# A change to a kernel

A Trainium2 kernel in Tile. Each change is traced through the code before it is run; then its result is given, and at the end why.

## The inputs

From the reference program:

~~~python
D_MODEL = 1024
BATCH = 1
SEQ = 512
DEPTH = 1
D_RNN = 1536
RNN_BLOCKS = 12
RNN_BLOCK = D_RNN // RNN_BLOCKS
RG_C = 8.0
CONV_K = 4
DN_HEADS = 8
DN_DK = 128
DN_DV = 128
DN_QK = DN_HEADS * DN_DK
DN_V = DN_HEADS * DN_DV
DN_QKV = 2 * DN_QK + DN_V
CHUNK = 64
D_FF = ((8 * D_MODEL + 3 * 256 - 1) // (3 * 256)) * 256
EPS = 1e-6
N_BA = 4 * DN_HEADS
N_GATES = 2 * D_MODEL
SPLIT_IDX = [D_RNN, 2 * D_RNN, 2 * D_RNN + DN_QKV, 2 * D_RNN + DN_QKV + DN_V,
             2 * D_RNN + DN_QKV + DN_V + N_BA]
N_IN = 2 * D_RNN + DN_QKV + DN_V + N_BA + N_GATES
kernel_name = "hybrid_rglru_gdn_parallel_encoder"
_drawn_inputs = setup_inputs
def setup_inputs(seed: int = 0) -> dict:
    key = jax.random.key(seed)
    ks = jax.random.split(key, 24)
    f32 = jnp.float32
    nrm = lambda k, shape, s: jax.random.normal(k, shape, f32) * s
    lam_u = jax.random.uniform(ks[9], (DEPTH, 2, D_RNN), f32, 0.9, 0.999) ** (1.0 / RG_C)
    dt = jnp.exp(jax.random.uniform(ks[14], (DEPTH, 2, DN_HEADS), f32, math.log(1e-3), math.log(1e-1)))
    return {
        "x": jax.random.normal(ks[0], (BATCH, SEQ, D_MODEL), f32),
        "mix_norm": 1.0 + nrm(ks[1], (DEPTH, D_MODEL), 0.02),
        "w_in": nrm(ks[2], (DEPTH, D_MODEL, N_IN), D_MODEL ** -0.5),
        "rg_conv_w": nrm(ks[3], (DEPTH, CONV_K, D_RNN), CONV_K ** -0.5),
        "rg_conv_b": nrm(ks[4], (DEPTH, D_RNN), 0.01),
        "rg_wa": nrm(ks[5], (DEPTH, 2, RNN_BLOCKS, RNN_BLOCK, RNN_BLOCK), RNN_BLOCK ** -0.5),
        "rg_ba": nrm(ks[6], (DEPTH, 2, D_RNN), 0.01),
        "rg_wx": nrm(ks[7], (DEPTH, 2, RNN_BLOCKS, RNN_BLOCK, RNN_BLOCK), RNN_BLOCK ** -0.5),
        "rg_bx": nrm(ks[8], (DEPTH, 2, D_RNN), 0.01),
        "rg_lambda": jnp.log(lam_u) - jnp.log1p(-lam_u),
        "w_rnn_proj": nrm(ks[10], (DEPTH, D_RNN, D_MODEL), D_RNN ** -0.5),
        "dn_conv_w": nrm(ks[11], (DEPTH, CONV_K, DN_QKV), CONV_K ** -0.5),
        "dn_a_log": jnp.log(jax.random.uniform(ks[12], (DEPTH, 2, DN_HEADS), f32, 1.0, 16.0)),
        "dn_dt_bias": jnp.log(jnp.expm1(dt)),
        "dn_norm": 1.0 + nrm(ks[13], (DEPTH, DN_DV), 0.02),
        "w_dn_proj": nrm(ks[15], (DEPTH, DN_V, D_MODEL), DN_V ** -0.5),
        "w_out": nrm(ks[16], (DEPTH, D_MODEL, D_MODEL), D_MODEL ** -0.5),
        "ffn_norm": 1.0 + nrm(ks[17], (DEPTH, D_MODEL), 0.02),
        "w_gate_up": nrm(ks[18], (DEPTH, D_MODEL, 2 * D_FF), D_MODEL ** -0.5),
        "w_down": nrm(ks[19], (DEPTH, D_FF, D_MODEL), D_FF ** -0.5),
        "final_norm": 1.0 + nrm(ks[20], (D_MODEL,), 0.02),
    }
def setup_inputs(seed=0):
    import zlib
    import numpy as np
    out = dict(_drawn_inputs(seed))
    spreads = {}
    factors = {'mix_norm': 3.827,
     'rg_ba': 64.0,
     'rg_bx': 59.869,
     'dn_norm': 8.0,
     'ffn_norm': 13.302,
     'final_norm': 8.762,
     'rg_conv_b': 5.351}
    for name, (base, spread) in spreads.items():
        noise = np.random.default_rng([zlib.crc32(name.encode()), seed]).standard_normal(out[name].shape)
        drawn = base * np.exp(spread * noise) if base else spread * noise
        out[name] = __import__('jax').numpy.asarray(drawn.astype(out[name].dtype))
    for name, factor in factors.items():
        out[name] = (out[name] * factor).astype(out[name].dtype)
    return out
~~~

## The kernel

This version passes the check below. Parts that the changes do not touch are left out, as marked.

~~~python
from contextlib import ExitStack
import concourse.bass as bass
import concourse.tile as tile
from concourse import mybir
from concourse._compat import with_exitstack
F32 = mybir.dt.float32
F32R = mybir.dt.float32r
BF16 = mybir.dt.bfloat16
AF = mybir.ActivationFunctionType
ALU = mybir.AluOpType
PSUM = bass.MemoryType.PSUM
DRAM = bass.MemoryType.DRAM
P = 128
D = 1024
S = 512
NT = S // P
KD = D // P
D_RNN = 1536
NB = D_RNN // P
H = 8
DQK = H * P
C_RX, C_RY, C_Q, C_K, C_V, C_Z = 0, 1536, 3072, 4096, 5120, 6144
C_BA, C_G = 7168, 7200
D_FF = 2816
NF = D_FF // P
EPS = 1e-6
@with_exitstack
def trunk(ctx: ExitStack, tc: tile.TileContext, x, mix_norm, w_in, rg_conv_w, rg_conv_b, rg_wa, rg_ba, rg_wx, rg_bx,
          rg_lambda, w_rnn_proj, dn_conv_w, dn_a_log, dn_dt_bias, dn_norm, w_dn_proj, w_out, ffn_norm, w_gate_up,
          w_down, final_norm, out):
    nc = tc.nc
    V, A, G, T = nc.vector, nc.scalar, nc.gpsimd, nc.tensor
    DQ = nc.gpsimd
    cp = ctx.enter_context(tc.tile_pool(name="cp", bufs=1))
    wp = ctx.enter_context(tc.tile_pool(name="wp", bufs=2))
    t2 = ctx.enter_context(tc.tile_pool(name="t2", bufs=12))
    t4 = ctx.enter_context(tc.tile_pool(name="t4", bufs=20))
    dn = ctx.enter_context(tc.tile_pool(name="dn", bufs=1))
    hp = ctx.enter_context(tc.tile_pool(name="hp", bufs=1))
    sp = ctx.enter_context(tc.tile_pool(name="sp", bufs=2))
    dp = ctx.enter_context(tc.tile_pool(name="dp", bufs=2, space=DRAM))
    ps = ctx.enter_context(tc.tile_pool(name="ps", bufs=3, space=PSUM))
    uid = [0]
    def nm(s):
        uid[0] += 1
        return f"{s}{uid[0]}"
    def bank(tag, bufs):
        return ps.tile([P, 512], F32, tag=tag, name=nm(tag), bufs=bufs)
    def mmb():
        return bank("mm", 3)
    def axb():
        return bank("ax", 3)
    def stb():
        return bank("st", 2)
    def two(dt=F32, shape=(P, 512)):
        return t2.tile(list(shape), dt, tag="t2", name=nm("t2_"))
    def four(dt=F32, shape=(P, 2, 512)):
        return t4.tile(list(shape), dt, tag="t4", name=nm("t4_"))
    def small(shape, tag, bufs=2, dt=F32):
        return sp.tile(list(shape), dt, tag=tag, name=nm(tag), bufs=bufs)
    def const(shape, tag, dt=F32):
        return cp.tile(list(shape), dt, tag=tag, name=tag)
    last_table = [None]
    def act(out_, in_, func, **kw):
        if last_table[0] is None:
            i = A.activation(out_, in_, func, **kw)
        else:
            with tc.issue_after(last_table[0]):
                i = A.activation(out_, in_, func, **kw)
        last_table[0] = i.ins
        return i
    def f(ap):
        return ap.bitcast(F32)
    ident = const([P, P], "ident")
    identb = const([P, P], "identb", BF16)
    upi, loi, su, sl = (const([P, P], n) for n in ("upi", "loi", "su", "sl"))
    ones = const([P, P], "ones")
    slr, sur = const([P, P], "slr", F32R), const([P, P], "sur", F32R)
    nmf, nmb = const([P, P], "nmf", BF16), const([P, P], "nmb", BF16)
    eps_t = const([P, 1], "eps_t")
    G.memset(ones, 1.0)
    G.memset(eps_t, EPS)
    for t, pat, cm, op in ((upi, 1, -1, ALU.is_ge), (su, 1, -1, ALU.is_gt), (loi, -1, 1, ALU.is_ge), (sl, -1, 1, ALU.is_gt)):
        G.affine_select(out=t, in_=ones, pattern=[[pat, P]], compare_op=op, fill=0.0, base=0, channel_multiplier=cm)
    V.tensor_tensor(ident, upi, loi, ALU.mult)
    V.tensor_copy(identb, ident)
    V.tensor_copy(slr, sl)
    V.tensor_copy(sur, su)
    V.tensor_scalar(nmf, sl, -1000.0, None, ALU.mult)
    V.tensor_scalar(nmb, su, -1000.0, None, ALU.mult)
    def load_gain(src):
        g = cp.tile([P, D], F32, tag="gain", name=nm("gain"))
        A.dma_start(g, src.partition_broadcast(P))
        return g
    def rms_rstd(src, tag):
        ssq = small([P, 1], "ssq", 4)
        junk = four(shape=(P, D))
        A.activation(junk, src, AF.Square, accum_out=ssq)
        rst = small([P, 1], "rst", 4)
        act(rst, ssq, AF.Sqrt, scale=1.0 / D, bias=eps_t)
        rin = small([P, 1], "rin", 4)
        V.reciprocal(rin, rst)
        return rin
    xs = []
    for c in range(NT):
        xc = four(shape=(P, D))
        A.dma_start(xc, x[0, c * P:(c + 1) * P, :])
        xs.append(xc)
    gain = load_gain(mix_norm[0])
    def norm_transpose(src, gain_, hh, hl, c):
        rin = rms_rstd(src, f"n{c}")
        xn = four(shape=(P, D))
        V.scalar_tensor_tensor(xn, src, rin, gain_, ALU.mult, ALU.mult)
        for g2 in range(2):
            pt = axb()
            for j in range(4):
                kt = 4 * g2 + j
                T.transpose(pt[:, j * P:(j + 1) * P], xn[:, kt * P:(kt + 1) * P], ident)
            pv = pt.rearrange("p (k t) -> p k t", k=4)
            ho = hh[:, 4 * g2:4 * g2 + 4, c * P:(c + 1) * P]
            A.copy(ho, pv)
            V.tensor_tensor(hl[:, 4 * g2:4 * g2 + 4, c * P:(c + 1) * P], pv, f(ho), ALU.subtract)
    hh = hp.tile([P, KD, S], F32R, tag="hh", name="hh1")
    hl = hp.tile([P, KD, S], F32R, tag="hl", name="hl1")
    for c in range(NT):
        norm_transpose(xs[c], gain, hh, hl, c)
    prow = two(shape=(P, 2, P))
    G.memset(prow, 0.0)
    par = const([P, 2, P], "par")
    rows = [(rg_conv_w[0], "k (b p) -> (k b) p", 48), (rg_conv_b, "o (b p) -> (o b) p", 12),
            (rg_ba[0], "d (b p) -> (d b) p", 24), (rg_bx[0], "d (b p) -> (d b) p", 24), (dn_norm, "o (b p) -> (o b) p", 1)]
    r0 = 0
    off = []
    for src, pat, n in rows:
        G.dma_start(prow[r0:r0 + n, 0, :], src.rearrange(pat, p=P))
        off.append(r0)
        r0 += n
    G.dma_start(prow[0:96, 1, :], dn_conv_w[0].rearrange("k (b p) -> (k b) p", p=P))
# ... lines 139 to 143 left out
    O_CW, O_CB, O_BA, O_BX, O_DN = off
    def pcol(i, j):
        return par[:, i, j:j + 1]
    rg_w = lambda k, b: pcol(0, O_CW + 12 * k + b)
    rg_b = lambda b: pcol(0, O_CB + b)
    dn_w = lambda k, b: pcol(1, 24 * k + b)
    zero_t = const([P, 1], "zero_t")
    G.memset(zero_t, 0.0)
    def softplus(dst, src, shape, tag):
        ab = small(shape, tag + "a", 1)
        A.activation(ab, src, AF.Abs)
        e = small(shape, tag + "e", 1)
        act(e, ab, AF.Exp, scale=-1.0)
        w = small(shape, tag + "w", 1)
        V.tensor_scalar(w, e, 1.0, None, ALU.add)
        ln = small(shape, tag + "l", 1)
        act(ln, w, AF.Ln)
        wm = small(shape, tag + "m", 1)
        V.tensor_scalar(wm, w, -1.0, None, ALU.add)
        V.tensor_tensor(wm, e, wm, ALU.subtract)
        V.reciprocal(w, w)
        V.tensor_tensor(wm, wm, w, ALU.mult)
        V.tensor_tensor(ln, ln, wm, ALU.add)
        V.scalar_tensor_tensor(dst, src, 0.0, ln, ALU.max, ALU.add)
    win = w_in[0].rearrange("(k p) n -> p k n", p=P)
    def weights(src, kk, m=P):
        raw = wp.tile([P, 8, P], F32, tag="wraw", name=nm("wraw"), bufs=3)
        hi = wp.tile([P, 8, P], F32R, tag="whi", name=nm("whi"))
        lo = wp.tile([P, 8, P], F32R, tag="wlo", name=nm("wlo"))
        nc.sync.dma_start(raw[:, :kk, :m], src)
        A.copy(hi[:, :kk, :m], raw[:, :kk, :m])
        V.tensor_tensor(lo[:, :kk, :m], raw[:, :kk, :m], f(hi[:, :kk, :m]), ALU.subtract)
        return hi, lo
    def mm3(po, hi, lo, xh, xl, kk, first, last, m=P):
        for k in range(kk):
            T.matmul(po, hi[:, k, :m], xh(k), start=first and k == 0, stop=False)
            T.matmul(po, hi[:, k, :m], xl(k), start=False, stop=False)
        for k in range(kk):
            T.matmul(po, lo[:, k, :m], xh(k), start=False, stop=last and k == kk - 1)
    def in_proj(col, m=P):
        hi, lo = weights(win[:, :, col:col + m], KD, m)
        po = mmb()
        mm3(po[:m, :], hi, lo, lambda k: hh[:, k, :], lambda k: hl[:, k, :], KD, True, True, m)
        return po
    def split(src, pair):
        A.copy(pair[:, 0, :], src)
        V.tensor_tensor(pair[:, 1, :], src, f(pair[:, 0, :]), ALU.subtract)
    def conv(po, w, bias):
        u = two()
        A.activation(u, po, AF.Identity, scale=w(2), bias=bias)
        V.scalar_tensor_tensor(u[:, 2:S], po[:, 0:S - 2], w(0), u[:, 2:S], ALU.mult, ALU.add)
        V.scalar_tensor_tensor(u[:, 1:S], po[:, 0:S - 1], w(1), u[:, 1:S], ALU.mult, ALU.add)
        V.scalar_tensor_tensor(u[:, 0:S - 1], po[:, 1:S], w(3), u[:, 0:S - 1], ALU.mult, ALU.add)
        return u
    dtb = const([P, 16], "dtb")
    alog = const([P, 16], "alog")
# ... lines 200 to 220 left out
    V.tensor_copy(cat[:, 64:88], lam)
    softplus(spt, cat, [P, 88], "sp")
    ea = const([P, 16], "ea")
    act(ea, alog, AF.Exp)
    gt = const([P, 64], "gt")
    V.scalar_tensor_tensor(gt.rearrange("p (a c) -> p a c", c=NT), spt[:, 0:64].rearrange("p (a c) -> p a c", c=NT), -1.0,
                           ea.unsqueeze(2).to_broadcast([P, 16, NT]), ALU.mult, ALU.mult)
    rgs = const([P, 24], "rgs")
    V.tensor_scalar(rgs, spt[:, 64:88], -8.0, None, ALU.mult)
    rgt = const([P, 24], "rgt")
    V.tensor_scalar(rgt, rgs, -0.5, None, ALU.mult)
    gh, gl = const([P, 64], "gh", F32R), const([P, 64], "gl", F32R)
    V.tensor_copy(gh, gt)
    V.tensor_tensor(gl, gt, f(gh), ALU.subtract)
    pg = axb()
    for d, (m1, m2) in enumerate(((upi, sl), (loi, su))):
        T.matmul(pg[:, 32 * d:32 * d + 32], m1, gt[:, 32 * d:32 * d + 32], start=True, stop=True)
        T.matmul(pg[:, 64 + 32 * d:96 + 32 * d], m2, gt[:, 32 * d:32 * d + 32], start=True, stop=True)
    T.matmul(pg[:, 128:192], ones, gt, start=True, stop=True)
    ge = const([P, 3, 64], "ge")
    act(ge.rearrange("p a b -> p (a b)"), pg[:, 0:192], AF.Exp)
    egc, elast, egl = ge[:, 0, :], ge[:, 1, :], ge[:, 2, :]
    negc = const([P, 64], "negc")
    V.tensor_scalar(negc, egc, -1.0, None, ALU.mult)
    wa = rg_wa[0].rearrange("d n k j -> k n d j")
    wx = rg_wx[0].rearrange("d n k j -> k n d j")
    yr = [None] * NB
    def rg_front(b):
        raw = wp.tile([P, 4, P], F32, tag="graw", name=nm("graw"), bufs=1)
        nc.sync.dma_start(raw[:, 0:2, :], wa[:, b])
        nc.sync.dma_start(raw[:, 2:4, :], wx[:, b])
        ghi = wp.tile([P, 4, P], F32R, tag="ghi", name=nm("ghi"), bufs=1)
        glo = wp.tile([P, 4, P], F32R, tag="glo", name=nm("glo"), bufs=1)
        A.copy(ghi, raw)
        V.tensor_tensor(glo, raw, f(ghi), ALU.subtract)
        po = in_proj(C_RX + b * P)
        u = conv(po, lambda k: rg_w(k, b), rg_b(b))
        us = four(F32R)
        split(u, us)
        r, i = four(), four()
        for q in range(4):
            d = q % 2
            pq = axb()
            T.matmul(pq, ghi[:, q, :], us[:, 0, :], start=True, stop=False)
            T.matmul(pq, ghi[:, q, :], us[:, 1, :], start=False, stop=False)
            T.matmul(pq, glo[:, q, :], us[:, 0, :], start=False, stop=True)
            dst = (r if q < 2 else i)[:, d, :]
            act(dst, pq, AF.Sigmoid, bias=pcol(0, (O_BA if q < 2 else O_BX) + 12 * d + b))
        V.tensor_tensor(i, i, u.unsqueeze(1).to_broadcast([P, 2, S]), ALU.mult)
        return r, i
    def rg_exp(b, r):
        a, th = four(), four()
        for d in range(2):
            act(a[:, d, :], r[:, d, :], AF.Exp, scale=rgs[:, 12 * d + b:12 * d + b + 1])
        for d in range(2):
            act(th[:, d, :], r[:, d, :], AF.Tanh, scale=rgt[:, 12 * d + b:12 * d + b + 1])
        return a, th
    def rg_rest(b, iu, a, th):
        act(th, th, AF.Sqrt)
        V.scalar_tensor_tensor(th, a, 1.0, th, ALU.add, ALU.mult)
        V.tensor_tensor(th, th, iu, ALU.mult)
        hs = four()
        V.tensor_tensor_scan(hs[:, 0, :], a[:, 0, :], th[:, 0, :], 0.0, ALU.mult, ALU.add)
        V.tensor_tensor_scan(hs[:, 1, ::-1], a[:, 1, ::-1], th[:, 1, ::-1], 0.0, ALU.mult, ALU.add)
        V.tensor_tensor(hs[:, 0, :], hs[:, 0, :], hs[:, 1, :], ALU.add)
        return hs
    def rg_out(b, hs):
        po = in_proj(C_RY + b * P)
        gy = two()
        act(gy, po, AF.Gelu_apprx_tanh)
        V.tensor_tensor(gy, hs[:, 0, :], gy, ALU.mult)
        y = four(F32R)
        split(gy, y)
        yr[b] = y
    def rg_group(bs):
        fr = [rg_front(b) for b in bs]
        ex = [rg_exp(b, r) for b, (r, i) in zip(bs, fr)]
        hs = [rg_rest(b, i, a, th) for b, (r, i), (a, th) in zip(bs, fr, ex)]
        for b, h_ in zip(bs, hs):
            rg_out(b, h_)
    mix = [None] * KD
    def gate_tile(col):
        po = in_proj(col)
        g = two()
        act(g, po, AF.Sigmoid)
        return g
    def k_proj(wv, n, kts, acts):
        po = mmb()
        done = 0
        while done < kts:
            kk = min(8 if kts == 8 else 6, kts - done)
            hi, lo = weights(wv[:, done:done + kk, n * P:(n + 1) * P], kk)
            mm3(po, hi, lo, lambda k: acts[done + k][:, 0, :], lambda k: acts[done + k][:, 1, :], kk, done == 0, done + kk == kts)
            done += kk
        return po
# ... lines 316 to 318 left out
    def dn_front(g):
# ... lines 320 to 347 left out
        act(rt, ssq, AF.Sqrt, bias=eps_t)
# ... lines 349 to 355 left out
        for hi_, h in enumerate(hs_):
# ... lines 357 to 360 left out
            V.tensor_tensor(vn[h].rearrange("p (c d) -> p c d", c=NT), pt.rearrange("p (c d) -> p c d", c=NT),
                            rt[:, 0, hi_, :].unsqueeze(2).to_broadcast([P, NT, P]), ALU.mult)
    sg, kd, na, yinv = {}, {}, {}, {}
    def dn_mats(g):
        hs_ = (2 * g, 2 * g + 1)
# ... lines 366 to 372 left out
        for d in range(2):
            for h in hs_:
                c0 = 32 * d + 4 * h
                rh, rl = two(F32R), two(F32R)
                mk = (upi if d == 0 else loi).unsqueeze(1).to_broadcast([P, NT, P])
                for r_, g_ in ((rh, gh), (rl, gl)):
                    V.tensor_tensor(r_.rearrange("p (c i) -> p c i", c=NT), mk, f(g_[:, c0:c0 + 4]).unsqueeze(2).to_broadcast([P, NT, P]), ALU.mult)
                pd = axb()
                lt = slr if d == 0 else sur
                T.matmul(pd, lt, rh, start=True, stop=False)
                T.matmul(pd, lt, rl, start=False, stop=False)
                T.matmul(pd.rearrange("p (c i) -> p c i", c=NT), identb, (nmf if d == 0 else nmb).unsqueeze(1).to_broadcast([P, NT, P]),
                         start=False, stop=True)
                dt_ = two()
                act(dt_, pd, AF.Exp)
                dts[d, h] = dt_
        na[g] = dn.tile([P, 2, 2, 8, P], F32, tag="na", name=nm("na"))
        for hi_, h in enumerate(hs_):
            for cc in range(2):
                pk = axb()
                for c2 in range(2):
                    c = 2 * cc + c2
                    T.matmul(pk[:, c2 * 256:(c2 + 1) * 256].rearrange("p (a i) -> p a i", a=2), kq[h][:, 0, c * P:(c + 1) * P],
                             kq[h][:, :, c * P:(c + 1) * P], start=True, stop=True)
                for c2 in range(2):
                    c = 2 * cc + c2
                    for d in range(2):
                        V.scalar_tensor_tensor(na[g][:, :, d, 4 * hi_ + c, :], pk[:, c2 * 256:(c2 + 1) * 256].rearrange("p (a i) -> p a i", a=2),
                                               s_[:, d, 4 * hi_ + c:4 * hi_ + c + 1],
                                               dts[d, h][:, c * P:(c + 1) * P].unsqueeze(1).to_broadcast([P, 2, P]), ALU.mult, ALU.mult)
        for hi_, h in enumerate(hs_):
            kd[h] = four(shape=(P, 2, NT, P))
            for d in range(2):
                for c in range(NT):
                    G.tensor_scalar(kd[h][:, d, c, :], ktok[h][:, c * P:(c + 1) * P], sE[:, d, 4 * hi_ + c:4 * hi_ + c + 1], 1.0, ALU.mult, ALU.mult)
    def dn_inverse(g):
        hs_ = (2 * g, 2 * g + 1)
        sn = dp.tile([4, 2, 8, 32, 32], F32, tag="sn", name=nm("sn"))
        Y = [na[g][:, 0, d] for d in range(2)]
        for b in range(4):
            DQ.dma_start(sn[b].rearrange("d p r c -> r d p c"), na[g][32 * b:32 * b + 32, 0, :, :, 32 * b:32 * b + 32])
        B = four(shape=(P, 32, 32))
        B2 = four(shape=(P, 32, 32))
        for b in range(4):
            DQ.dma_start(B[8 * b:8 * b + 8], sn[b, 0])
            DQ.dma_start(B2[32 + 8 * b:40 + 8 * b], sn[b, 1])
        V.tensor_copy(B[32:64], B2[32:64].rearrange("p r c -> p c r"))
        X = four(shape=(P, 32, 32))
        V.tensor_scalar(X[0:64], B[0:64], -1.0, None, ALU.mult)
        tmp = two(shape=(P, 256))
        for l in range(30, 0, -1):
            n = 31 - l
            tv = tmp[0:64, 0:l * n].rearrange("p (j c) -> p j c", j=l)
            V.tensor_tensor(tv, B[0:64, 0:l, l:l + 1].to_broadcast([64, l, n]), X[0:64, l, l + 1:32].unsqueeze(1).to_broadcast([64, l, n]), ALU.mult)
            V.tensor_tensor(X[0:64, 0:l, l + 1:32], X[0:64, 0:l, l + 1:32], tv, ALU.subtract)
        V.memset(X.rearrange("p r c -> p (r c)")[0:64, 0:1024:33], 1.0)
        XT = B2
        V.tensor_copy(XT[0:64], X[0:64].rearrange("p r c -> p c r"))
        sy = dp.tile([2, 4, 2, 8, 32, 32], F32, tag="sy", name=nm("sy"))
        for d in range(2):
            for z in range(2):
                src = X if z == d else XT
                for b in range(4):
                    DQ.dma_start(sy[z, b, d], src[32 * d + 8 * b:32 * d + 8 * b + 8])
        Z = four(shape=(P, 2, 8, 64))
        G.memset(Z, 0.0)
        for b in range(4):
            DQ.dma_start(na[g][32 * b:32 * b + 32, 0, :, :, 32 * b:32 * b + 32], sy[0, b].rearrange("d p r c -> r d p c"))
            o = 32 * (b % 2)
            DQ.dma_start(Z[32 * b:32 * b + 32, :, :, o:o + 32], sy[1, b].rearrange("d p r c -> r d p c"))
        pr = axb()
        for hi_, h in enumerate(hs_):
            for c in range(NT):
                p8 = 4 * hi_ + c
                for b0 in (0, 2):
                    b1 = b0 + 1
                    for d, (i0, i1) in enumerate(((b0, b1), (b1, b0))):
                        T.matmul(pr[32 * i1:32 * i1 + 32, 32 * p8:32 * p8 + 32], Y[d][32 * i0:32 * i0 + 32, p8, 32 * i1:32 * i1 + 32],
                                 Z[32 * i0:32 * i0 + 32, d, p8, 32 * (i0 % 2):32 * (i0 % 2) + 32], start=True, stop=True,
                                 tile_position=(32 * i0, 32 * i1))
        R = two(shape=(P, 512))
# ... lines 454 to 477 left out
        A.activation(R2, pr2, AF.Copy, scale=-1.0)
# ... lines 479 to 486 left out
    def dn_state(g):
        hs_ = (2 * g, 2 * g + 1)
        Y = yinv[g]
        chains = [(d, hi_) for d in range(2) for hi_ in range(2)]
        st = two()
# ... lines 492 to 573 left out
        act(so, so, AF.Sqrt, scale=1.0 / P, bias=eps_t)
# ... lines 575 to 591 left out
    def rnn_side(n):
        po = in_proj(C_G + n * P)
        g = two()
        act(g, po, AF.Sigmoid)
        po2 = k_proj(wr, n, NB, yr)
        V.tensor_tensor(mixs[n // 2][:, n % 2, :], po2, g, ALU.mult)
    def dn_gate(n):
        po = in_proj(C_G + D + n * P)
        act(gds[n // 2][:, n % 2, :], po, AF.Sigmoid)
    dn_front(0)
    for g in range(4):
# ... lines 603 to 608 left out
        if g == 0:
            for n in range(KD):
                rnn_side(n)
        else:
            for n in range(3 * g - 3, min(3 * g, KD)):
                dn_gate(n)
    mh = []
    for n in range(KD):
        po = k_proj(wd, n, KD, ydn)
        m_ = mixs[n // 2][:, n % 2, :]
        t_ = two()
        V.tensor_tensor(t_, po, gds[n // 2][:, n % 2, :], ALU.mult)
        V.tensor_tensor(t_, t_, m_, ALU.add)
        y = four(F32R)
        split(t_, y)
        mh.append(y)
    x1 = []
    for c in range(NT):
        xc = four(shape=(P, D))
        A.dma_start(xc, x[0, c * P:(c + 1) * P, :])
        x1.append(xc)
    gain2 = load_gain(ffn_norm[0])
    def weights_w(src):
        raw = wp.tile([P, 2, 512], F32, tag="wraw", name=nm("wraw"), bufs=3)
        nc.sync.dma_start(raw, src)
        hi = four(F32R)
        lo = four(F32R)
        A.copy(hi, raw)
        V.tensor_tensor(lo, raw, f(hi), ALU.subtract)
        return hi, lo
    wo = w_out[0].rearrange("(k p) n -> p k n", p=P)
    hh2 = hp.tile([P, KD, S], F32R, tag="hh", name="hh2")
    hl2 = hp.tile([P, KD, S], F32R, tag="hl", name="hl2")
    for half in range(2):
        ws = [weights_w(wo[:, 2 * k2:2 * k2 + 2, half * 512:(half + 1) * 512]) for k2 in range(4)]
        for c in range(NT):
            po = mmb()
            cs_ = slice(c * P, (c + 1) * P)
            for k in range(KD):
                hi, lo = ws[k // 2]
                T.matmul(po, mh[k][:, 0, cs_], hi[:, k % 2, :], start=k == 0, stop=False)
                T.matmul(po, mh[k][:, 0, cs_], lo[:, k % 2, :], start=False, stop=False)
                T.matmul(po, mh[k][:, 1, cs_], hi[:, k % 2, :], start=False, stop=k == KD - 1)
            xv = x1[c][:, half * 512:(half + 1) * 512]
            V.tensor_tensor(xv, po, xv, ALU.add)
            if half:
                norm_transpose(x1[c], gain2, hh2, hl2, c)
    wg = w_gate_up[0].rearrange("(k p) n -> p k n", p=P)
    fa = []
    for n in range(NF):
        pos = []
        for c0 in (n * P, D_FF + n * P):
            hi, lo = weights(wg[:, :, c0:c0 + P], KD)
            po = mmb()
            mm3(po, hi, lo, lambda k: hh2[:, k, :], lambda k: hl2[:, k, :], KD, True, True)
            pos.append(po)
        s_ = two()
        act(s_, pos[0], AF.Silu)
        V.tensor_tensor(s_, s_, pos[1], ALU.mult)
        y = four(F32R)
        split(s_, y)
        fa.append(y)
    gain3 = load_gain(final_norm)
    wdn = w_down[0].rearrange("(k p) n -> p k n", p=P)
    banks = [[(mmb, mmb, mmb, axb, axb, axb, stb, stb)[2 * c + hf]() for hf in range(2)] for c in range(NT)]
    for k in range(NF):
        raw = wp.tile([P, 1024], F32, tag="wraw", name=nm("wraw"), bufs=3)
        nc.sync.dma_start(raw, wdn[:, k, :])
        hi = wp.tile([P, 1024], F32R, tag="whi", name=nm("whi"))
        lo = wp.tile([P, 1024], F32R, tag="wlo", name=nm("wlo"))
        A.copy(hi, raw)
        V.tensor_tensor(lo, raw, f(hi), ALU.subtract)
        for c in range(NT):
            cs_ = slice(c * P, (c + 1) * P)
            for hf in range(2):
                hs_ = slice(hf * 512, (hf + 1) * 512)
                T.matmul(banks[c][hf], fa[k][:, 0, cs_], hi[:, hs_], start=k == 0, stop=False)
                T.matmul(banks[c][hf], fa[k][:, 0, cs_], lo[:, hs_], start=False, stop=False)
                T.matmul(banks[c][hf], fa[k][:, 1, cs_], hi[:, hs_], start=False, stop=k == NF - 1)
    for c in range(NT):
        for hf in range(2):
            xv = x1[c][:, hf * 512:(hf + 1) * 512]
            V.tensor_tensor(xv, banks[c][hf], xv, ALU.add)
        rin = rms_rstd(x1[c], f"f{c}")
        V.scalar_tensor_tensor(x1[c], x1[c], rin, gain3, ALU.mult, ALU.mult)
        nc.sync.dma_start(out[0, c * P:(c + 1) * P, :], x1[c])
_INS = ["x", "mix_norm", "w_in", "rg_conv_w", "rg_conv_b", "rg_wa", "rg_ba", "rg_wx", "rg_bx", "rg_lambda", "w_rnn_proj",
        "dn_conv_w", "dn_a_log", "dn_dt_bias", "dn_norm", "w_dn_proj", "w_out", "ffn_norm", "w_gate_up", "w_down", "final_norm"]
_OUTS = [((1, 512, 1024), "float32")]
def kernel(**inputs):
    import numpy as _np
    import concourse.bacc as _bacc
    import concourse.tile as _tile
    from concourse import mybir as _mybir
    from concourse.bass_utils import run_bass_kernel_spmd as _run
    nc = _bacc.Bacc("TRN2", target_bir_lowering=False, num_devices=1)
    arrays, args = {}, []
    for name in _INS:
        a = _np.ascontiguousarray(inputs[name])
        arrays[f"in_{name}_dram"] = a
        args.append(nc.dram_tensor(f"in_{name}_dram", a.shape, _mybir.dt.from_np(a.dtype), kind="ExternalInput").ap())
    for i, (shape, dtype) in enumerate(_OUTS):
        dt = _mybir.dt.from_np(_np.dtype(dtype))
        args.append(nc.dram_tensor(f"out_{i}_dram", shape, dt, kind="ExternalOutput").ap())
    with _tile.TileContext(nc) as tc:
        trunk(tc, *args)
    r = _run(nc, [arrays], core_ids=[0])
    got = tuple(r.results[0][f"out_{i}_dram"] for i in range(len(_OUTS)))
    return got[0]
~~~

## The check

Each version is built for the chip and then run in the instruction-level simulator with its race detector on. The run must end, and the outputs must be finite and agree with the reference within bounds. A version can fail by a data race, a semaphore race, a deadlock, NaN or inf, wrong values, a read of memory that it has not written, or a refusal by the build. The simulator fills memory that was never written with NaN and refuses most reads of bytes that still belong to an earlier tile. Tile gives a tile its slot at its first write; tiles of one tag take their slots in the order in which the code first writes them, while other ready work may be reordered; a deadlock over slots is found when the kernel is built.

## Change 1, to the kernel above

~~~diff
--- before.py
+++ after.py
@@ -24,17 +24,267 @@
 D_FF = 2816
 NF = D_FF // P
 EPS = 1e-6
+SWITCH = 12.0
+N2, N4 = 12, 20
+class Plan:
+    TABLES = {AF.Exp: ("exp", "lnexp"), AF.Tanh: ("exp", "sigmoid", "silu", "gelu"), AF.Sigmoid: ("sigmoid",), AF.Sqrt: ("sqrt",),
+              AF.Ln: ("lnexp",), AF.Silu: ("silu",), AF.Gelu_apprx_tanh: ("gelu",)}
+    def __init__(self, nc):
+        self.nc = nc
+        self.ops = []
+        self.t = 0.0
+        self.tags = {}
+        self.tile_tag = {}
+        self.hist = {}
+        self.keep = set()
+    def tile(self, pool, shape, dt, tag, bufs, name):
+        ap = pool.tile(list(shape), dt, tag=tag, name=name, bufs=bufs)
+        self.tile_tag[ap.tensor.name] = tag
+        self.tags[tag] = bufs
+        return ap
+    @staticmethod
+    def region(ap):
+        t = ap.tensor
+        name = t.name
+        dims = list(ap.ap)
+        if ap.space == PSUM:
+            return name, 0, P, 1
+        if ap.space == DRAM:
+            lo = hi = ap.offset
+            for s, n in dims:
+                lo, hi = (lo, hi + s * (n - 1)) if s >= 0 else (lo + s * (n - 1), hi)
+            return name, lo, hi + 1, 1
+        pitch = 1
+        for n in t.shape[1:]:
+            pitch *= n
+        p0, off = divmod(ap.offset, pitch)
+        free = [(s, n) for s, n in dims[1:] if s != 0 and n > 1]
+        free.sort(key=lambda d: abs(d[0]))
+        starts, run = [off], 1
+        for s, n in free:
+            if s < 0:
+                starts, s = [x + s * (n - 1) for x in starts], -s
+            if s <= run:
+                run = s * (n - 1) + run
+            else:
+                starts = [x + s * i for x in starts for i in range(n)]
+        gran = max(1, pitch // 256)
+        mask = 0
+        for x in starts:
+            a, b = x // gran, (x + run - 1) // gran
+            mask |= ((1 << (b - a + 1)) - 1) << a
+        return name, p0, p0 + dims[0][1], mask
+    def add(self, eng, fn, outs, ins, cost, tail=0.0, table=None):
+        i = len(self.ops)
+        deps = set()
+        touched = set()
+        for aps, write in ((ins, False), (outs, True)):
+            for ap in aps:
+                name, p0, p1, mask = self.region(ap)
+                if name not in self.tile_tag and name not in self.keep:
+                    continue
+                touched.add(name)
+                h = self.hist.setdefault(name, [])
+                for j, q0, q1, m, w in h:
+                    if (write or w) and j != i and q0 < p1 and p0 < q1 and m & mask:
+                        deps.add(j)
+        for aps, write in ((ins, False), (outs, True)):
+            for ap in aps:
+                name, p0, p1, mask = self.region(ap)
+                if name not in self.tile_tag and name not in self.keep:
+                    continue
+                h = self.hist[name]
+                if write:
+                    h[:] = [r for r in h if not (p0 <= r[1] and r[2] <= p1 and r[3] | mask == mask) or r[0] == i]
+                h.append((i, p0, p1, mask, write))
+        self.ops.append((eng, fn, deps, touched, cost, tail, table, self.t))
+    def order(self):
+        import heapq
+        ops = self.ops
+        n = len(ops)
+        left = [len(o[2]) for o in ops]
+        users = [[] for _ in range(n)]
+        for i, o in enumerate(ops):
+            for d in o[2]:
+                users[d].append(i)
+        uses, first = {}, {}
+        for i, o in enumerate(ops):
+            for name in o[3]:
+                if name in self.tile_tag:
+                    uses[name] = uses.get(name, 0) + 1
+                    first[name] = min(first.get(name, (1e18, 0)), (o[7], i))
+        free = dict(self.tags)
+        queue = {tag: [] for tag in self.tags}
+        for name, key in first.items():
+            queue[self.tile_tag[name]].append((key, name))
+        for q in queue.values():
+            q.sort()
+        held = set()
+        ready = {e: [] for e in ("PE", "DVE", "ACT", "POOL", "SP")}
+        busy = dict.fromkeys(ready, False)
+        events = []
+        bus = [0.0]
+        table = [None]
+        result = []
+        start = {}
+        def slots(i):
+            need = [name for name in ops[i][3] if name in self.tile_tag and name not in held]
+            for name in need:
+                tag = self.tile_tag[name]
+                ahead = 0
+                for key, other in queue[tag]:
+                    if other == name:
+                        break
+                    ahead += 1
+                    if ahead >= free[tag]:
+                        return None
+                if free[tag] <= ahead:
+                    return None
+            return need
+        def pick(e, now):
+            best = None
+            for key in ready[e]:
+                k, i = key
+                o = ops[i]
+                if e == "ACT" and o[6] is not None and table[0] not in o[6]:
+                    k += SWITCH
+                if best is not None and (k, i) >= best[0]:
+                    continue
+                if slots(i) is None:
+                    continue
+                best = ((k, i), key)
+            return best and best[1]
+        def launch(e, now):
+            key = pick(e, now)
+            if key is None:
+                return
+            ready[e].remove(key)
+            i = key[1]
+            o = ops[i]
+            for name in slots(i):
+                tag = self.tile_tag[name]
+                free[tag] -= 1
+                held.add(name)
+                queue[tag].remove((first[name], name))
+            c = o[4]
+            if e == "ACT" and o[6] is not None and table[0] not in o[6]:
+                table[0] = o[6][0]
+                c += 1283
+            done = now + c
+            busy[e] = True
+            start[i] = now
+            result.append(i)
+            heapq.heappush(events, (done, 0, i, e))
+            if o[5]:
+                end = max(bus[0], done + 1000) + o[5]
+                bus[0] = end
+                heapq.heappush(events, (end + 900, 1, i, e))
+            else:
+                heapq.heappush(events, (done, 1, i, e))
+        for i in range(n):
+            if not left[i]:
+                heapq.heappush(ready[ops[i][0]], (ops[i][7], i))
+        now = 0.0
+        while True:
+            for e in ready:
+                if not busy[e]:
+                    launch(e, now)
+            if not events:
+                break
+            now = events[0][0]
+            while events and events[0][0] <= now:
+                _, kind, i, e = heapq.heappop(events)
+                if kind == 0:
+                    busy[e] = False
+                elif kind == 2:
+                    ready[e].append((ops[i][7], i))
+                else:
+                    for name in ops[i][3]:
+                        if name in self.tile_tag:
+                            uses[name] -= 1
+                            if not uses[name]:
+                                held.discard(name)
+                                free[self.tile_tag[name]] += 1
+                    for u in users[i]:
+                        left[u] -= 1
+                        if not left[u]:
+                            ue = ops[u][0]
+                            if ue == ops[i][0]:
+                                ready[ue].append((ops[u][7], u))
+                            else:
+                                heapq.heappush(events, (now + 70, 2, u, ue))
+        if len(result) < n:
+            stuck = [i for i in range(n) if i not in start and not left[i]]
+            raise RuntimeError(f"{len(result)} of {n}: stuck {[(ops[i][0], ops[i][7], [(x, self.tile_tag.get(x)) for x in ops[i][3]]) for i in stuck[:6]]} free {free}")
+        self.now = now
+        self.start = start
+        return result
+def elems(ap):
+    n = 1
+    for s, m in list(ap.ap)[1:]:
+        n *= m
+    return n
+class Rec:
+    def __init__(self, plan, eng, real):
+        self.plan, self.eng, self.real = plan, eng, real
+    def __getattr__(self, op):
+        real = getattr(self.real, op)
+        def call(*a, **kw):
+            args = list(a) + list(kw.values())
+            aps = [x for x in args if hasattr(x, "ap") and hasattr(x, "tensor")]
+            out = kw.get("out", a[0] if a else None)
+            outs = [out] + ([kw["accum_out"]] if kw.get("accum_out") is not None else [])
+            ins = [x for x in aps if not any(x is o for o in outs)]
+            big = [x for x in ins if elems(x) > 1 or x.space == PSUM]
+            n = max([elems(out)] + [elems(x) for x in ins])
+            psum = any(x.space == PSUM for x in aps)
+            ptr = sum(1 for x in ins if elems(x) == 1) if n > 1 else 0
+            table, tail = None, 0.0
+            e = self.eng
+            if op == "dma_start":
+                tail = max(out.nbytes(), 1) / 330.0
+                cost = 650 if e == "SP" else 1000 if e == "POOL" else 60
+                if min(list(out.ap)[-1][1], list(a[1].ap)[-1][1]) < 128:
+                    tail *= 2
+            elif e == "PE":
+                rhs = a[2] if op == "matmul" else a[1]
+                n = elems(out)
+                four_ = rhs.dtype == F32
+                cols = elems(a[1]) if op == "matmul" else P
+                if four_:
+                    cost = max(n, 128 if cols > 64 else 64 if cols > 32 else 32) * 4 / 2.4
+                else:
+                    cost = max(n / 2.4, 107 if rhs.dtype == F32R else 54)
+            elif e == "ACT":
+                cost = (51 if psum else 93) + 0.834 * n + 93 * ptr + (93 if len(outs) > 1 else 0)
+                if op == "activation":
+                    table = Plan.TABLES.get(a[2])
+            elif e == "DVE":
+                if op == "reciprocal":
+                    cost = 69 + 6.25 * n
+                elif op in ("tensor_tensor", "tensor_tensor_scan"):
+                    cost = 69 + 1.042 * n
+                elif op == "scalar_tensor_tensor":
+                    cost = 130 + 1.042 * n
+                else:
+                    cost = 68 + (1.042 if psum else 0.521) * n + 61 * ptr
+            else:
+                cost = {"tensor_tensor": 150 + 2.1 * n, "memset": 35 + 0.834 * n}.get(op, 240 + 0.84 * n)
+            self.plan.add(e, lambda: real(*a, **kw), outs, ins, cost, tail, table)
+        return call
 @with_exitstack
 def trunk(ctx: ExitStack, tc: tile.TileContext, x, mix_norm, w_in, rg_conv_w, rg_conv_b, rg_wa, rg_ba, rg_wx, rg_bx,
           rg_lambda, w_rnn_proj, dn_conv_w, dn_a_log, dn_dt_bias, dn_norm, w_dn_proj, w_out, ffn_norm, w_gate_up,
           w_down, final_norm, out):
     nc = tc.nc
-    V, A, G, T = nc.vector, nc.scalar, nc.gpsimd, nc.tensor
-    DQ = nc.gpsimd
+    plan = Plan(nc)
+    V, A, G, T = Rec(plan, "DVE", nc.vector), Rec(plan, "ACT", nc.scalar), Rec(plan, "POOL", nc.gpsimd), Rec(plan, "PE", nc.tensor)
+    Q = Rec(plan, "SP", nc.sync)
+    DQ = G
     cp = ctx.enter_context(tc.tile_pool(name="cp", bufs=1))
     wp = ctx.enter_context(tc.tile_pool(name="wp", bufs=2))
-    t2 = ctx.enter_context(tc.tile_pool(name="t2", bufs=12))
-    t4 = ctx.enter_context(tc.tile_pool(name="t4", bufs=20))
+    t2 = ctx.enter_context(tc.tile_pool(name="t2", bufs=N2))
+    t4 = ctx.enter_context(tc.tile_pool(name="t4", bufs=N4))
     dn = ctx.enter_context(tc.tile_pool(name="dn", bufs=1))
     hp = ctx.enter_context(tc.tile_pool(name="hp", bufs=1))
     sp = ctx.enter_context(tc.tile_pool(name="sp", bufs=2))
@@ -44,31 +294,27 @@
     def nm(s):
         uid[0] += 1
         return f"{s}{uid[0]}"
-    def bank(tag, bufs):
-        return ps.tile([P, 512], F32, tag=tag, name=nm(tag), bufs=bufs)
+    def new(pool, shape, tag, bufs, dt=F32):
+        return plan.tile(pool, shape, dt, tag, bufs, nm(tag))
     def mmb():
-        return bank("mm", 3)
+        return new(ps, (P, 512), "mm", 3)
     def axb():
-        return bank("ax", 3)
+        return new(ps, (P, 512), "ax", 3)
     def stb():
-        return bank("st", 2)
+        return new(ps, (P, 512), "st", 2)
     def two(dt=F32, shape=(P, 512)):
-        return t2.tile(list(shape), dt, tag="t2", name=nm("t2_"))
+        return new(t2, shape, "t2", N2, dt)
     def four(dt=F32, shape=(P, 2, 512)):
-        return t4.tile(list(shape), dt, tag="t4", name=nm("t4_"))
+        return new(t4, shape, "t4", N4, dt)
     def small(shape, tag, bufs=2, dt=F32):
-        return sp.tile(list(shape), dt, tag=tag, name=nm(tag), bufs=bufs)
+        return new(sp, shape, tag, bufs, dt)
     def const(shape, tag, dt=F32):
-        return cp.tile(list(shape), dt, tag=tag, name=tag)
-    last_table = [None]
+        return new(cp, shape, tag, 1, dt)
     def act(out_, in_, func, **kw):
-        if last_table[0] is None:
-            i = A.activation(out_, in_, func, **kw)
-        else:
-            with tc.issue_after(last_table[0]):
-                i = A.activation(out_, in_, func, **kw)
-        last_table[0] = i.ins
-        return i
+        A.activation(out_, in_, func, **kw)
+        return len(plan.ops) - 1
+    def at(t):
+        plan.t = t
     def f(ap):
         return ap.bitcast(F32)
     ident = const([P, P], "ident")
@@ -89,7 +335,7 @@
     V.tensor_scalar(nmf, sl, -1000.0, None, ALU.mult)
     V.tensor_scalar(nmb, su, -1000.0, None, ALU.mult)
     def load_gain(src):
-        g = cp.tile([P, D], F32, tag="gain", name=nm("gain"))
+        g = new(cp, (P, D), "gain", 1)
         A.dma_start(g, src.partition_broadcast(P))
         return g
     def rms_rstd(src, tag):
@@ -120,8 +366,8 @@
             ho = hh[:, 4 * g2:4 * g2 + 4, c * P:(c + 1) * P]
             A.copy(ho, pv)
             V.tensor_tensor(hl[:, 4 * g2:4 * g2 + 4, c * P:(c + 1) * P], pv, f(ho), ALU.subtract)
-    hh = hp.tile([P, KD, S], F32R, tag="hh", name="hh1")
-    hl = hp.tile([P, KD, S], F32R, tag="hl", name="hl1")
+    hh = new(hp, (P, KD, S), "hh", 1, F32R)
+    hl = new(hp, (P, KD, S), "hl", 1, F32R)
     for c in range(NT):
         norm_transpose(xs[c], gain, hh, hl, c)
     prow = two(shape=(P, 2, P))
@@ -167,10 +413,10 @@
         V.scalar_tensor_tensor(dst, src, 0.0, ln, ALU.max, ALU.add)
     win = w_in[0].rearrange("(k p) n -> p k n", p=P)
     def weights(src, kk, m=P):
-        raw = wp.tile([P, 8, P], F32, tag="wraw", name=nm("wraw"), bufs=3)
-        hi = wp.tile([P, 8, P], F32R, tag="whi", name=nm("whi"))
-        lo = wp.tile([P, 8, P], F32R, tag="wlo", name=nm("wlo"))
-        nc.sync.dma_start(raw[:, :kk, :m], src)
+        raw = new(wp, (P, 8, P), "wraw", 3, F32)
+        hi = new(wp, (P, 8, P), "whi", 2, F32R)
+        lo = new(wp, (P, 8, P), "wlo", 2, F32R)
+        Q.dma_start(raw[:, :kk, :m], src)
         A.copy(hi[:, :kk, :m], raw[:, :kk, :m])
         V.tensor_tensor(lo[:, :kk, :m], raw[:, :kk, :m], f(hi[:, :kk, :m]), ALU.subtract)
         return hi, lo
@@ -246,11 +492,11 @@
     wx = rg_wx[0].rearrange("d n k j -> k n d j")
     yr = [None] * NB
     def rg_front(b):
-        raw = wp.tile([P, 4, P], F32, tag="graw", name=nm("graw"), bufs=1)
-        nc.sync.dma_start(raw[:, 0:2, :], wa[:, b])
-        nc.sync.dma_start(raw[:, 2:4, :], wx[:, b])
-        ghi = wp.tile([P, 4, P], F32R, tag="ghi", name=nm("ghi"), bufs=1)
-        glo = wp.tile([P, 4, P], F32R, tag="glo", name=nm("glo"), bufs=1)
+        raw = new(wp, (P, 4, P), "graw", 1, F32)
+        Q.dma_start(raw[:, 0:2, :], wa[:, b])
+        Q.dma_start(raw[:, 2:4, :], wx[:, b])
+        ghi = new(wp, (P, 4, P), "ghi", 1, F32R)
+        glo = new(wp, (P, 4, P), "glo", 1, F32R)
         A.copy(ghi, raw)
         V.tensor_tensor(glo, raw, f(ghi), ALU.subtract)
         po = in_proj(C_RX + b * P)
@@ -386,7 +632,7 @@
                 dt_ = two()
                 act(dt_, pd, AF.Exp)
                 dts[d, h] = dt_
-        na[g] = dn.tile([P, 2, 2, 8, P], F32, tag="na", name=nm("na"))
+        na[g] = new(dn, (P, 2, 2, 8, P), "na", 1)
         for hi_, h in enumerate(hs_):
             for cc in range(2):
                 pk = axb()
@@ -407,7 +653,7 @@
                     G.tensor_scalar(kd[h][:, d, c, :], ktok[h][:, c * P:(c + 1) * P], sE[:, d, 4 * hi_ + c:4 * hi_ + c + 1], 1.0, ALU.mult, ALU.mult)
     def dn_inverse(g):
         hs_ = (2 * g, 2 * g + 1)
-        sn = dp.tile([4, 2, 8, 32, 32], F32, tag="sn", name=nm("sn"))
+        sn = new(dp, (4, 2, 8, 32, 32), "sn", 2)
         Y = [na[g][:, 0, d] for d in range(2)]
         for b in range(4):
             DQ.dma_start(sn[b].rearrange("d p r c -> r d p c"), na[g][32 * b:32 * b + 32, 0, :, :, 32 * b:32 * b + 32])
@@ -428,7 +674,7 @@
         V.memset(X.rearrange("p r c -> p (r c)")[0:64, 0:1024:33], 1.0)
         XT = B2
         V.tensor_copy(XT[0:64], X[0:64].rearrange("p r c -> p c r"))
-        sy = dp.tile([2, 4, 2, 8, 32, 32], F32, tag="sy", name=nm("sy"))
+        sy = new(dp, (2, 4, 2, 8, 32, 32), "sy", 2)
         for d in range(2):
             for z in range(2):
                 src = X if z == d else XT
@@ -629,16 +875,16 @@
         x1.append(xc)
     gain2 = load_gain(ffn_norm[0])
     def weights_w(src):
-        raw = wp.tile([P, 2, 512], F32, tag="wraw", name=nm("wraw"), bufs=3)
-        nc.sync.dma_start(raw, src)
+        raw = new(wp, (P, 2, 512), "wraw", 3, F32)
+        Q.dma_start(raw, src)
         hi = four(F32R)
         lo = four(F32R)
         A.copy(hi, raw)
         V.tensor_tensor(lo, raw, f(hi), ALU.subtract)
         return hi, lo
     wo = w_out[0].rearrange("(k p) n -> p k n", p=P)
-    hh2 = hp.tile([P, KD, S], F32R, tag="hh", name="hh2")
-    hl2 = hp.tile([P, KD, S], F32R, tag="hl", name="hl2")
+    hh2 = new(hp, (P, KD, S), "hh", 1, F32R)
+    hl2 = new(hp, (P, KD, S), "hl", 1, F32R)
     for half in range(2):
         ws = [weights_w(wo[:, 2 * k2:2 * k2 + 2, half * 512:(half + 1) * 512]) for k2 in range(4)]
         for c in range(NT):
@@ -672,10 +918,10 @@
     wdn = w_down[0].rearrange("(k p) n -> p k n", p=P)
     banks = [[(mmb, mmb, mmb, axb, axb, axb, stb, stb)[2 * c + hf]() for hf in range(2)] for c in range(NT)]
     for k in range(NF):
-        raw = wp.tile([P, 1024], F32, tag="wraw", name=nm("wraw"), bufs=3)
-        nc.sync.dma_start(raw, wdn[:, k, :])
-        hi = wp.tile([P, 1024], F32R, tag="whi", name=nm("whi"))
-        lo = wp.tile([P, 1024], F32R, tag="wlo", name=nm("wlo"))
+        raw = new(wp, (P, 1024), "wraw", 3, F32)
+        Q.dma_start(raw, wdn[:, k, :])
+        hi = new(wp, (P, 1024), "whi", 2, F32R)
+        lo = new(wp, (P, 1024), "wlo", 2, F32R)
         A.copy(hi, raw)
         V.tensor_tensor(lo, raw, f(hi), ALU.subtract)
         for c in range(NT):
@@ -691,7 +937,10 @@
             V.tensor_tensor(xv, banks[c][hf], xv, ALU.add)
         rin = rms_rstd(x1[c], f"f{c}")
         V.scalar_tensor_tensor(x1[c], x1[c], rin, gain3, ALU.mult, ALU.mult)
-        nc.sync.dma_start(out[0, c * P:(c + 1) * P, :], x1[c])
+        Q.dma_start(out[0, c * P:(c + 1) * P, :], x1[c])
+    with tc.manual_schedule():
+        for i in plan.order():
+            plan.ops[i][1]()
 _INS = ["x", "mix_norm", "w_in", "rg_conv_w", "rg_conv_b", "rg_wa", "rg_ba", "rg_wx", "rg_bx", "rg_lambda", "w_rnn_proj",
         "dn_conv_w", "dn_a_log", "dn_dt_bias", "dn_norm", "w_dn_proj", "w_out", "ffn_norm", "w_gate_up", "w_down", "final_norm"]
 _OUTS = [((1, 512, 1024), "float32")]
~~~

### Trace

1. The diff, hunk by hunk.
- Module head: adds `SWITCH`, `N2, N4 = 12, 20`, class `Plan` (`tile`, `region`, `add`, `order`), `elems` and `Rec`.
- `trunk` head: V, A, G, T and the new Q become recorders; `DQ = G`; t2 and t4 keep 12 and 20 slots.
- Helpers: `new` replaces direct `tile` calls for mm 3, ax 3, st 2, t2, t4, small and const; `act` loses `tc.issue_after`; `at` is added.
- gain, hh, hl, wraw 3, whi 2, wlo 2, graw/ghi/glo 1, na 1, sn 2, sy 2 go through `new`.
- `nc.sync.dma_start` becomes `Q.dma_start` in `weights`, `rg_front`, `weights_w`, the down loop and the output store.
- Tail: `with tc.manual_schedule()` replays `plan.order()`.
Partly left out: dn_front, dn_inverse, dn_mats, dn_out, dn_state, and the lines around `par`, `cat`, `mixs`. They are not guessed at.

2. Recording. `call` stores `lambda: real(*a, **kw)`. Do late-bound loop variables leak in? `a`, `kw` and `real` are locals of that call or of its own `__getattr__` frame, so each operation keeps its arguments. `xh(k)` is evaluated before `T.matmul` is called. The views in `lambda k: acts[done + k][:, 0, :]` are therefore fixed while `done` has the right value.

3. Operand collection. `outs = [out]` plus `accum_out`; the rest of `args`, keyword values included, are inputs. `act(..., bias=eps_t)` therefore records `eps_t` as a read. `affine_select(out=t, in_=ones)` takes `kw.get("out")` and reads `ones`. In `V.tensor_tensor(i, i, ...)` the input is the same object as the output and is dropped from `ins`. Does that lose a dependence? The write entry of the same region meets every earlier read and write through `write or w`, so nothing is lost. In `conv`, `u[:, 2:S]` is built twice, giving two objects, and both are recorded.

4. `region` on SBUF. The whole tile X, (P,32,32): pitch 1024, gran 4. The view "p r c -> p c r" has steps 32 and 1; sorted, step 1 gives run 32, then 32 <= 32 gives run 1024, the full mask. The diagonal 0:1024:33 has step 33 > 1, so starts are 0, 33, ..., 1023, one bit each. For `B[0:64, 0:l, l:l+1].to_broadcast` at l=30 the zero step drops out, leaving 30 starts at 30, 62, ..., 958. At l=1 one start remains, element 1. The partition range is 0 to 64.
The reversed scan `hs[:, 1, ::-1]` begins at element 1023 with step -1, count 512. The start becomes 1023-511 = 512 and run 512, so elements 512 to 1023 are marked, as they should be.
`na[g][32b:32b+32, 0, :, :, 32b:32b+32]`: pitch 4096, gran 16. At b=3 the offset is 96*4096+96, which divides into partition 96 and element 96. Step 128 exceeds run 32, so 16 starts follow. Correct.

5. `region` elsewhere. PSUM returns the whole tile, so every matmul into one bank keeps its recorded order. The Trainium skill's PSUM page says a `first_mm` matmul clears the bits of the bank over the quadrants it writes. In `pg`, `pk` and `pr` several starts share one bank; whole-tile dependences retain the order of the passing code. DRAM uses a flat low-to-high span: `sn[1]` covers elements 16384 to 32767, and the read `sn[1, 0]` overlaps it, so B's load follows the store.

6. History trimming. A write deletes records inside its coarse mask. With gran 4 or 16 the mask may cover elements the write never touches. Could a live writer vanish? The deleted record had its partitions inside and its mask a subset, so the preceding loop already put it into `deps`. Anyone who would have met it also meets the new record i, which is a write. The ordering is transitive and survives. An example is `prow`: memset on 128 partitions, then DMA rows 0:48. The memset record is not covered, stays, and still orders rows 48:60.

7. One name per tile. History is keyed by `ap.tensor.name`. Does `f(hi)` keep the name? `bitcast(F32)` over a 4-byte dtype changes neither size nor pitch, and nothing printed gives the view another tensor. If the name did change, `lo = raw - f(hi)` would lose its edge to `A.copy`. No printed line shows such a rename; this remains the most exposed assumption.

8. Topological order. `left[i]` counts deps and falls only on kind-1 events, at completion. DMA completion is the later event, `end + 900`. `result.append(i)` happens at launch, after all deps completed. Hence the replay lists every writer before its reader, whatever the cost figures are. The estimates shift speed only. The real semaphores still come from Tile's tracking of the replayed instructions, DMAs included, so no claim rests on queue order being completion order.

9. Slots, first trips. mm has 3. The first `in_proj` has ahead 0 and free 3, so free becomes 2. The second and third follow. The fourth meets free 0 and `slots` returns None until the first tile's `uses` reaches 0. `uses` counts one per operation since `touched` is a set, and is lowered once on kind 1. A slot thus returns only after every accessor was issued and finished.

10. Overtaking. Could a later tile take the slot an earlier one needs? A tile with `ahead` earlier waiting tiles is allowed only if free > ahead. After it takes one, free >= ahead, and each waiting earlier tile still has its own slot. When one of those goes, both numbers drop together. So overtaking cannot cause a stall. Without it the allocation is by order of first access per tag with the same `bufs` and the same code order as the passing version, which had the additional `issue_after` edges.
A middle case is na, bufs 1: na[1]'s first write waits until the last access of na[0]. hh and hl, bufs 1: hh2 is first written in `norm_transpose` at half=1, after the `mh` values that depend on the gate projections from hh. gain is written three times over one slot, each after the uses of the one before.

11. End of kernel. `banks` takes 3 mm, 3 ax, 2 st: 8 tiles in 8 banks, all first touched at k=0, held through k=21. Earlier ax and mm users (transposes into hh2, the FFN products) have no dependence on banks, so they drain. For k=21, wraw slots free after hi and lo are made; whi and wlo free after the eight outputs' matmuls. No circle appears.

12. The event loop. With plan.t = 0 everywhere, keys are (0, i); an ACT table miss scores 12. Can a miss starve? It loses only to ready matching work, which is finite, so it runs eventually. `heappush` at the start and plain `append`/`remove` later are mixed, but `pick` scans the whole list. A blocked engine is tried again after every event. `queue[tag].remove((first[name], name))` matches the stored tuple exactly.

13. Tags and space. Plan keys tags by name across pools. Printed const and small tags differ ("sp" plus a letter against "spt"-like consts; ssq, rst, rin have 4 each time). Pool shapes and bufs match the old ones, so SBUF does not grow. All tiles are declared before the replay; a slot is given at first write, so early declaration costs nothing.

14. Table choice and ACT order. The removed `issue_after` fixed only the order between table functions. Was data ordering riding on it? `rg_exp` writes a and th from r, and `rg_rest` reads th: recorded regions order these. The Trainium skill's ScalarE page says the back end places a load before every activation that needs one, so a changed order leaves values alone.

15. Weighing. No missing edge, slot circle or illegal operand was found. The operations and operands are those of the passing code in another topological order. The residual risks are an interface detail (`nbytes()`, `manual_schedule`, the name under `bitcast`) and an operation with a second output in unseen lines. The riskiest access is the read through `f(hi)` in `weights`, closed by `name = t.name` together with `if (write or w) and j != i ... deps.add(j)`. The forecast is a pass.

Verdict before the run: it passes the check (chance of passing: 83 in 100).

### Result

The version passed the check.

## Why change 1 passed

A near version read memory that it had not written, or went out of bounds:

~~~text
RuntimeError: Attempt to read data for sbuf tensor hh1_98 (id: 23) accessed memory that's uninitialized
~~~

From that version to this one:

~~~diff
--- before.py
+++ after.py
@@ -367,6 +367,6 @@
             A.copy(ho, pv)
             V.tensor_tensor(hl[:, 4 * g2:4 * g2 + 4, c * P:(c + 1) * P], pv, f(ho), ALU.subtract)
-    hh = hp.tile([P, KD, S], F32R, tag="hh", name="hh1")
-    hl = hp.tile([P, KD, S], F32R, tag="hl", name="hl1")
+    hh = new(hp, (P, KD, S), "hh", 1, F32R)
+    hl = new(hp, (P, KD, S), "hl", 1, F32R)
     for c in range(NT):
         norm_transpose(xs[c], gain, hh, hl, c)
@@ -884,6 +884,6 @@
         return hi, lo
     wo = w_out[0].rearrange("(k p) n -> p k n", p=P)
-    hh2 = hp.tile([P, KD, S], F32R, tag="hh", name="hh2")
-    hl2 = hp.tile([P, KD, S], F32R, tag="hl", name="hl2")
+    hh2 = new(hp, (P, KD, S), "hh", 1, F32R)
+    hl2 = new(hp, (P, KD, S), "hl", 1, F32R)
     for half in range(2):
         ws = [weights_w(wo[:, 2 * k2:2 * k2 + 2, half * 512:(half + 1) * 512]) for k2 in range(4)]
~~~

The replay keeps only the orders that `Plan.add` records, and `add` skips any operand with `if name not in self.tile_tag and name not in self.keep`. `keep` starts as `set()` and no printed line fills it, so an edge exists only for tiles made through `new`, where `plan.tile` fills `tile_tag`. That rule comes from the code.

In the near version hh and hl came straight from `hp.tile`. Their accesses got no history and no edges. Nothing in the plan held back the subtract that reads `f(ho)`, or the `in_proj` matmuls that read `hh[:, k, :]`, until `A.copy(ho, pv)` had been listed. The message names hh1 as read while uninitialized. It does not name the reader, which is likely one of those two. The emitted order already had the read first, and Tile's tracking of that order cannot put the write ahead of it.

With `new(hp, (P, KD, S), "hh", 1, F32R)` the copy's write is recorded, every overlapping reader gets it in `deps`, and `left[i]` holds the reader until it completes. Registration also puts the second hh and hl under the plan's single-slot count. In the kernel before the change there was no replay, and code order with Tile's tracking protected these reads.

On a chip. No chip run of this version is shown, and a pass in the simulator leaves that open.

The trace in hindsight. The forecast was right. Step 8 decided it: `result.append(i)` follows completed dependences. But its "whatever the cost figures are" rests on every tile that is written and later read, the DRAM tiles `sn` and `sy` included, being registered, and no step quotes the `tile_tag` filter or checks that condition. Step 1 merely lists hh and hl as moved to `new`, so the place that actually broke was not tested.

Step 12 is false in "It loses only to ready matching work": operations whose table is `None`, such as `A.copy` or the Square and Identity activations, take no `SWITCH` penalty and win too. The work is still finite, so the conclusion stands.

The pass settles the doubts of steps 7 and 15 about names under `bitcast`, `nbytes()` and `manual_schedule` for this build. Registration of tiles made in left-out lines is unseen.

To carry over. When a change replays recorded instructions in a computed order, check that every tile written and later read is registered with the recorder, since an unregistered tile is filtered out and gets no dependence edge.
